# Encoder layers: gated FFNs around attention with a spatial gating branch

A Trainium2 kernel in raw Bass, and a series of changes to it. Each change is traced through the code, then its result is given.

The kernel keeps two 128-token tiles in `xs` and runs `DEPTH` layers, each a gated FFN, a mixer with attention and spatial gating, and a second FFN. SP streams weights in units of 2048 columns into three raw slots; ScalarE rounds each unit into one of six slots of `w_hi`, and VectorE writes the remainder into `w_lo`. TensorE sums three hi and lo products per weight block in PSUM, while ScalarE and VectorE evacuate the banks and GpSimd computes the inverse root mean squares. Each engine runs its own program. Counted semaphores order them, with thresholds that functions such as `n_used` and `n_x_new` compute from the layer and either the position or the phase, tile and half.

## The inputs

The reference program's inputs, by name, type and shape:

~~~text
x: float32 [1, 256, 1024]
ffn1_norm: float32 [2, 1024]
ffn1_w_in: float32 [2, 1024, 5632]
ffn1_w_out: float32 [2, 2816, 1024]
mix_norm: float32 [2, 1024]
w_mix_in: float32 [2, 1024, 1792]
sgu_norm: float32 [2, 512]
sgu_w: float32 [2, 4, 128, 128]
sgu_b: float32 [2, 4, 128]
q_norm: float32 [2, 64]
k_norm: float32 [2, 64]
sink: float32 [2, 8]
rel_bias: float32 [32, 8]
w_mix_out: float32 [2, 1024, 1024]
ffn2_norm: float32 [2, 1024]
ffn2_w_in: float32 [2, 1024, 5632]
ffn2_w_out: float32 [2, 2816, 1024]
~~~

## The kernel

This version passes the check below. Parts that the changes do not touch are left out, as marked.

~~~python
from contextlib import ExitStack
import numpy as np
import concourse.bass as bass
from concourse import mybir
F32 = mybir.dt.float32
F32R = mybir.dt.float32r
BF16 = mybir.dt.bfloat16
ACT = mybir.ActivationFunctionType
ALU = mybir.AluOpType
AX_X = mybir.AxisListType.X
P = 128
EPS = 1e-6
NEG_INF = -1e30
WINDOW = 128
N_BUCKETS = 32
MAX_DISTANCE = 128
SLOTS = 6
RAW = 3
UNIT = 2048
FC = 256
LAYER_POS = 78
EMPTY = 44
BIAS_AFTER = 6
LAYER_UNITS = LAYER_POS - 1
FFN_BASE = (0, 45)
POS_KV, POS_Q, POS_V, POS_U, POS_OUT = 33, 34, 36, 38, 40
OUT_TILES = (4, 6, 0, 2)
RAW_UNITS = tuple(len([p for p in range(LAYER_POS) if p % RAW == r and p != EMPTY]) for r in range(RAW))
def nth(p):
    return p if p < EMPTY else p - 1
def pos_in(f, c, u):
    return FFN_BASE[f] + (u if c == 0 else 3 * c - 1 + u)
def pos_out(f, c):
    return FFN_BASE[f] + (3 * c + 4 if c < 10 else 32)
def bucket_of(rel):
# ... lines 36 to 41 left out
def runs_of_buckets():
    rel = np.arange(-WINDOW, WINDOW + 1)
    b = bucket_of(rel)
    cuts = [0] + [i for i in range(1, len(b)) if b[i] != b[i - 1]] + [len(b)]
    return [(int(rel[a]), int(rel[z - 1]) + 1, int(b[a])) for a, z in zip(cuts, cuts[1:])]
FILLS = ["ws", "k0", "q0", "k1", "q1", "p0a", "p0b", "p1a", "p1b", "p2a", "p2b", "o0", "p3a", "p3b", "a0", "o1", "a1"]
BY_ACT = [n for n in FILLS if not n.endswith("b")]
BY_DVE = [n for n in FILLS if n.endswith("b") or n[0] in "oa"]
PROJ = ["KV", "Q", "V", "U"]
TAKEN = ["KV0", "Q0", "KV1", "Q1", "V0", "V1", "U0", "U1"]
NORMED = ["K0", "Q0", "K1", "Q1", "V0", "V1"]
def encoder(nc, x, ffn1_norm, ffn1_w_in, ffn1_w_out, mix_norm, w_mix_in, sgu_norm, sgu_w, sgu_b,
            q_norm, k_norm, sink, rel_bias, w_mix_out, ffn2_norm, ffn2_w_in, ffn2_w_out, out):
    _, S, D = x.shape
    DEPTH = ffn1_w_in.shape[0]
    DFF = ffn1_w_out.shape[1]
    NCH = DFF // FC
    MIX_A = sgu_norm.shape[1]
    NG = sgu_w.shape[1]
    HD = q_norm.shape[1]
    NH = sink.shape[1]
    KT = D // P
# ... lines 64 to 70 left out
    RELS = 2 * S - 1
    bias_rows = nc.dram_tensor("bias_rows", (NH, P, RELS), F32, kind="Internal").ap()
    with ExitStack() as ctx:
        def sb(name, shape, dt=F32):
            return ctx.enter_context(nc.sbuf_tensor(name, shape, dt))
        def bank(name):
            return ctx.enter_context(nc.psum_tensor(name, [P, 512], F32))
        def sem(name):
            return ctx.enter_context(nc.semaphore(name))
# ... lines 80 to 90 left out
        sc = sb("sc", [P, 2, 4, S])
        xg = sc[:, 0, :, :].rearrange("p (a b) n -> p a (b n)", a=2)
        bias = sb("bias", [P, NH, 3 * P])
        qs = sb("qs", [P, 2, MIX_A])
        kv = sb("kv", [P, 2, 4 * HD])
        kd = sb("kd", [P, 2, 2, P])
        qT = sb("qT", [P, 2, 4, P])
        kT = sb("kT", [P, 2, S])
        gv = sb("gv", [P, 2, MIX_A])
        wsT = sb("wsT", [P, NG * P])
        o = sb("o", [P, NH * HD])
        sq = sb("sq", [P, MIX_A])
        ws = sb("ws", [P, NG, P])
        sgain = sb("sgain", [P, MIX_A])
        sinks = sb("sinks", [P, NH])
        ident = sb("ident", [P, P])
        NROW = 60
# ... lines 108 to 110 left out
        G_Q, G_K, G_B = 3 * KT, 3 * KT + 1, 3 * KT + 2
# ... lines 112 to 126 left out
        U = [bank("U0"), bank("U1")]
        acc = [[bank("C0"), bank("C1")], [bank("D0"), bank("D1")]]
        C0, C1 = acc[0]
        TR = [bank("TR0"), bank("TR1")]
        PROJ_BANK = {"KV0": U[0], "KV1": U[1], "Q0": C0, "Q1": C1, "V0": U[0], "V1": U[1],
                     "U0": acc[1][0], "U1": U[0]}
        PV, SG = acc[1][1], U[1]
# ... lines 134 to 151 left out
        silu_done = sem("silu_done")
        h_done = sem("h_done")
        hT_psum = sem("hT_psum")
        hT_hi_done = sem("hT_hi_done")
        hT_lo_done = sem("hT_lo_done")
        acc_ready = sem("acc_ready")
        x_new = sem("x_new")
        xT_psum = sem("xT_psum")
        xg_done = sem("xg_done")
        xT_hi_done = sem("xT_hi_done")
        xT_lo_done = sem("xT_lo_done")
        ms_done = sem("ms_done")
        inv_done = sem("inv_done")
# ... lines 165 to 186 left out
        def n_unit(L, p, j=0):
            return L * LAYER_UNITS + j * 6 + (nth(p) + 1)
        def n_used(L, p, j=0):
            return L * LAYER_UNITS + j * 6 + (SLOTS + nth(p) + 1)
        def n_slot_free(L, p, j=0):
            if p < SLOTS:
                return L * LAYER_UNITS + (p + 1)
            return n_used(L, p - SLOTS if p - SLOTS != EMPTY else p - 2 * SLOTS, j)
        def n_raw_free(L, p, j=0):
            if p < RAW:
                return L * LAYER_UNITS + (p + 1)
            q = p - RAW if p - RAW != EMPTY else p - 2 * RAW
            return L * LAYER_UNITS + j * 6 + (RAW + nth(q) + 1)
        def n_loaded(L, p, j=0):
            k = p // RAW - (1 if p > EMPTY and p % RAW == EMPTY % RAW else 0)
            return L * (32 * RAW_UNITS[p % RAW]) + j * 64 + 32 * (k + 1)
        def n_ffn(L, f, c, t, j=0):
            return L * (4 * NCH) + j * 4 + (2 * NCH * f + 2 * c + t + 1)
        def n_gu(L, f, c, j=0):
            return L * (2 * NCH) + j * 2 + (NCH * f + c + 1)
        def n_tran(L, q, t, half):
            return L * 12 + (4 * q + 2 * t + half + 1)
        def n_x_new(L, ph, t, half):
            return L * 12 + (4 * (ph + 1) + 2 * t + half + 1)
        def n_inv(L, q, t):
            return L * 6 + (2 * q + t + 1)
        def n_of(L, names, name):
            return L * len(names) + (names.index(name) + 1)
        block = ctx.enter_context(nc.Block())
        @block.sync
        def _(sp):
            def load(L, p, parts, j=0):
# ... lines 219 to 221 left out
                for d, s in parts(dst):
                    sp.dma_start(d, s).then_inc(unit_loaded[p % RAW], 16)
            def load_in(L, f, c, u, j=0):
                def parts(dst):
                    d = dst.rearrange("p (k g n) -> p k g n", k=4, g=2)
                    for g in range(2):
                        cols = bass.ds(j * (2 * FC) + (g * DFF + c * FC), FC)
                        yield d[:, :, g, :], w_in[f][bass.ds(L, 1), :, 4 * u:4 * u + 4, cols][0]
                load(L, pos_in(f, c, u), parts, j)
            def load_out(L, f, c, j=0):
                def parts(dst):
                    for kk in range(2):
                        yield (dst[:, kk * D:(kk + 1) * D],
                               w_out[f][bass.ds(L, 1), :, bass.ds(j * 4 + (2 * c + kk), 1), :][0, :, 0, :])
                load(L, pos_out(f, c), parts, j)
            def load_mix(L, p, col, width, k0):
                def parts(dst):
                    n = UNIT // width // 2
                    d = dst.rearrange("p (k n) -> p k n", n=width)
                    for i in range(2):
                        yield (d[:, i * n:(i + 1) * n, :],
                               mix_in[bass.ds(L, 1), :, k0 + i * n:k0 + (i + 1) * n, col:col + width][0])
                load(L, p, parts)
            def load_mix_out(L, i):
                def parts(dst):
                    for kk in range(2):
                        yield dst[:, kk * D:(kk + 1) * D], mix_out[bass.ds(L, 1), :, OUT_TILES[i] + kk, :][0]
                load(L, POS_OUT + i, parts)
            def ffn_weights(L, f):
                def chunk(c, j=0):
                    load_in(L, f, c + 1, 0, j)
                    load_in(L, f, c + 1, 1, j)
                    load_out(L, f, c, j)
                chunk(0)
                with sp.Fori(0, 4) as j:
                    chunk(1, j)
                    chunk(2, j)
                chunk(9)
                load_out(L, f, 10)
            for t in range(2):
                sp.dma_start(xs[:, t, :], x_tiles[t]).then_inc(x_loaded[t], 16)
                load_in(0, 0, 0, t)
            with sp.Fori(0, DEPTH) as L:
                ffn_weights(L, 0)
                load_mix(L, POS_KV, 3 * MIX_A, 4 * HD, 0)
                for i, (p, col) in enumerate([(POS_Q, 2 * MIX_A), (POS_V, MIX_A), (POS_U, 0)]):
                    for u in range(2):
                        load_mix(L, p + u, col, MIX_A, 4 * u)
# ... lines 270 to 279 left out
            for t in range(2):
                for half in range(2):
                    sp.wait_ge(x_new, n_x_new(DEPTH - 1, 2, t, half))
                    cols = slice(half * 512, (half + 1) * 512)
                    sp.dma_start(out_tiles[t][:, cols], xs[:, t, cols]).then_inc(stored, 16)
            sp.wait_ge(stored, 64)
        @block.gpsimd
        def _(pool):
            steps = 0
            def step(ins, L=0, count=True):
                nonlocal steps
                steps += 1
                ins.then_inc(pool_step, 1)
                pool.wait_ge(pool_step, L * per_layer + steps)
# ... lines 294 to 298 left out
            for r0, v in ((48, q_norm), (50, k_norm)):
                pool.dma_start(rows[r0:r0 + 2, :].rearrange("l (a d) -> l a d", a=2),
                               v.unsqueeze(1).to_broadcast([DEPTH, 2, HD])).then_inc(head_rows_loaded, 16)
            pool.dma_start(rows[52:60, :], sgu_b.rearrange("l g p -> (l g) p")).then_inc(head_rows_loaded, 16)
            step(pool.memset(brow, NEG_INF))
            pool.wait_ge(rb_loaded, 16)
# ... lines 305 to 308 left out
            def rsqrt(L, dst, src, tmp, n, width):
                pool.sem_inc(turns_pool, 1)
                step(pool.tensor_scalar(tmp, src, 1.0 / n, EPS, ALU.mult, ALU.add), L)
                return pool.tensor_tensor(dst, tmp, mhalf[:, 0:width], ALU.pow)
            def inverse_rms(L, q, t):
                pool.wait_ge(ms_done, n_inv(L, q, t))
                rsqrt(L, inv[:, t:t + 1], ms[:, t:t + 1], mean[:, 30 + t:31 + t], D, 1).then_inc(inv_done, 1)
# ... lines 316 to 320 left out
            def norm(L, name, c0, groups, n):
                pool.wait_ge(sums_done, n_of(L, NORMED, name))
                return rsqrt(L, rstd[:, c0:c0 + groups], sums[:, c0:c0 + groups], mean[:, c0:c0 + groups], n, groups)
# ... lines 324 to 334 left out
            with pool.Fori(0, DEPTH) as L:
                pool.wait_ge(units_used, L * LAYER_UNITS + SLOTS)
                pool.dma_start(ws[:, :, :], sgu_w.rearrange("l g p q -> l p g q")[bass.ds(L, 1)][0]).then_inc(mix_params, 16)
                pool.dma_start(sgain[:, :], sgu_norm[bass.ds(L, 1), :].partition_broadcast(P)[:, 0, :]).then_inc(mix_params, 16)
# ... lines 339 to 341 left out
                for t in range(2):
# ... lines 343 to 347 left out
                    pool.tensor_tensor(qv, qv, rstd[:, 4 + 8 * t:12 + 8 * t].unsqueeze(2).to_broadcast([P, NH, HD]),
                                       ALU.mult).then_inc(q_normed, 1)
                pool.wait_ge(mix_params, L * 48 + 48)
                for t in range(2):
# ... lines 352 to 354 left out
                    step(pool.tensor_tensor(vv, vv, rstd[:, 20 + 4 * t:24 + 4 * t].unsqueeze(2).to_broadcast([P, NG, P]),
                                            ALU.mult), L)
                    pool.tensor_tensor(gv[:, t, :], gv[:, t, :], sgain[:, :], ALU.mult).then_inc(v_normed, 1)
                for q in (2, 3):
                    inverse_rms(L, q, 0)
                    inverse_rms(L, q, 1)
                assert steps - first == per_layer, steps - first
        @block.scalar
        def _(act):
            def split(L, p, j=0):
                act.wait_ge(unit_loaded[p % RAW], n_loaded(L, p, j))
                act.wait_ge(units_used, n_slot_free(L, p, j))
                a = 0
                if p == 0:
                    a = UNIT // 2
                    act.activation(w_hi[:, 0, 0:a], raw[:, 0, 0:a], ACT.Copy).then_inc(half_hi, 1)
                act.activation(w_hi[:, p % SLOTS, a:], raw[:, p % RAW, a:], ACT.Copy).then_inc(hi_ready, 1)
            def silu(L, f, c, t, j=0):
                if t == 0:
                    act.wait_ge(gu_ready, n_gu(L, f, c, j))
                else:
                    act.wait_ge(units_used, n_used(L, pos_in(f, c, 1), j))
                if c == 0:
                    act.wait_ge(inv_done, n_inv(L, 2 * f, t))
                else:
                    act.wait_ge(h_done, n_ffn(L, f, c - 1, t, j))
                act.activation(gate[:, t, :], U[t][:, 0:FC], ACT.Silu, scale=inv[:, t:t + 1]).then_inc(silu_done, 1)
            def take_hT(L, f, c, t, j=0):
                act.wait_ge(hT_psum, n_ffn(L, f, c, t, j))
                act.activation(hT_hi[:, c % 2, :, t * P:(t + 1) * P],
                               TR[t][:, 0:FC].rearrange("p (k n) -> p k n", k=2), ACT.Copy).then_inc(hT_hi_done, 1)
            def sum_squares(L, ph, t):
                if ph < 0:
                    act.wait_ge(x_loaded[t], 16)
                else:
                    act.wait_ge(x_new, n_x_new(L, ph, t, 1))
                if ph >= 0 or t == 1:
                    act.wait_ge(ms_done, n_inv(L, ph + 1, t) - 1)
                act.activation(sq[:, :].bitcast(BF16), xs[:, t, :], ACT.Square, accum_out=ms[:, t:t + 1]).then_inc(ms_done, 1)
            def take_xT(L, q, t):
                for half in range(2):
                    act.wait_ge(xg_done, n_tran(L, q, t, half))
                    act.activation(xT_hi[:, 4 * half:4 * half + 4, t * P:(t + 1) * P],
                                   xg[:, half, :].rearrange("p (k n) -> p k n", k=4), ACT.Copy).then_inc(xT_hi_done, 1)
            def ffn(L, f, after):
                def chunk(c, j=0):
                    if c > 0:
                        silu(L, f, c - 1, 1, j)
                    split(L, pos_in(f, c + 1, 0), j)
                    if c > 0:
                        take_hT(L, f, c - 1, 0, j)
                        take_hT(L, f, c - 1, 1, j)
                    silu(L, f, c, 0, j)
                    split(L, pos_in(f, c + 1, 1), j)
                    split(L, pos_out(f, c), j)
                chunk(0)
                with act.Fori(0, 4) as j:
                    chunk(1, j)
                    chunk(2, j)
                chunk(9)
                silu(L, f, 9, 1)
                split(L, pos_out(f, 10))
                take_hT(L, f, 9, 0)
                take_hT(L, f, 9, 1)
                silu(L, f, 10, 0)
                if after is None:
                    with act.If(L < DEPTH - 1):
                        split(L + 1, 0)
                        split(L + 1, 1)
                else:
                    for p in after[0:2]:
                        split(L, p)
                silu(L, f, 10, 1)
                take_hT(L, f, 10, 0)
                if after is not None:
                    split(L, after[2])
                take_hT(L, f, 10, 1)
                sum_squares(L, 2 * f, 0)
                take_xT(L, 2 * f + 1, 0)
                sum_squares(L, 2 * f, 1)
            def take(L, name, dst, func, width):
                t = int(name[-1])
                if t == 0:
                    act.wait_ge(proj_ready, n_of(L, PROJ, name[:-1]))
                else:
                    last = {"KV": POS_KV, "Q": POS_Q + 1, "V": POS_V + 1, "U": POS_U + 1}[name[:-1]]
                    act.wait_ge(units_used, n_used(L, last))
                if name[:-1] == "KV":
                    act.wait_ge(inv_done, n_inv(L, 1, t))
                act.activation(dst, PROJ_BANK[name][:, 0:width], func, scale=inv[:, t:t + 1]).then_inc(proj_taken, 1)
            def evacuate(L, name, dst, width=512, scale=1.0):
                n = FILLS.index(name)
                act.wait_ge(tr_filled, n_of(L, FILLS, name))
                src = TR[n % 2][:, 0:width]
                if len(dst.shape) == 3:
                    src = src.rearrange("p (k n) -> p k n", k=dst.shape[1])
                act.activation(dst, src, ACT.Copy, scale=scale).then_inc(tr_act, 1)
            def exps(L, r):
                t, half = divmod(r, 2)
                act.wait_ge(scores_biased, L * 4 + (r + 1))
                for i in range(4):
                    c = t * NH + 4 * half + i
                    act.activation(sc[:, r % 2, i, :], sc[:, r % 2, i, :], ACT.Exp, bias=nmx[:, c:c + 1],
                                   accum_out=den[:, c:c + 1])
                c = t * NH + 4 * half
                act.activation(esink[:, c:c + 4], sd[:, c:c + 4], ACT.Exp).then_inc(probs_ready, 1)
            act.dma_start(rows[0:2 * KT, :], ffn1_norm.rearrange("l (k p) -> (l k) p", p=P)).then_inc(gain_loaded, 16)
            with nc.allow_non_contiguous_dma(reason="256 numbers, once"):
                act.dma_start(rb[:, :], rel_bias.rearrange("b h -> h b")).then_inc(rb_loaded, 16)
            for r0, v in ((16, mix_norm), (32, ffn2_norm)):
                act.dma_start(rows[r0:r0 + 2 * KT, :], v.rearrange("l (k p) -> (l k) p", p=P)).then_inc(rows_loaded, 16)
            sum_squares(0, -1, 0)
            take_xT(0, 0, 0)
            split(0, 0)
            sum_squares(0, -1, 1)
            split(0, 1)
            with act.Fori(0, DEPTH) as L:
                take_xT(L, 0, 1)
                ffn(L, 0, [POS_KV, POS_Q, POS_Q + 1])
                take_xT(L, 1, 1)
                take(L, "KV0", kv[:, 0, :], ACT.Copy, 4 * HD)
                split(L, POS_V)
                take(L, "Q0", qs[:, 0, :], ACT.Copy, MIX_A)
                evacuate(L, "ws", wsT[:, :])
                split(L, POS_V + 1)
                take(L, "KV1", kv[:, 1, :], ACT.Copy, 4 * HD)
                split(L, POS_U)
                evacuate(L, "k0", kT[:, :, 0:P], 2 * P, gcur[:, G_K:G_K + 1])
                take(L, "Q1", qs[:, 1, :], ACT.Copy, MIX_A)
                evacuate(L, "q0", qT[:, 0, :, :], 512, gcur[:, G_Q:G_Q + 1])
                split(L, POS_U + 1)
                evacuate(L, "k1", kT[:, :, P:2 * P], 2 * P, gcur[:, G_K:G_K + 1])
                evacuate(L, "q1", qT[:, 1, :, :], 512, gcur[:, G_Q:G_Q + 1])
                split(L, POS_OUT)
                exps(L, 0)
                exps(L, 1)
                evacuate(L, "p0a", pT[:, 0, :])
                take(L, "V0", gv[:, 0, :], ACT.Gelu_apprx_tanh, MIX_A)
                take(L, "V1", gv[:, 1, :], ACT.Gelu_apprx_tanh, MIX_A)
# ... lines 494 to 515 left out
        def _(dve):
            steps = 0
            per_layer = 0
            def step(ins, L=0):
                nonlocal steps
                steps += 1
                ins.then_inc(dve_step, 1)
                dve.wait_ge(dve_step, L * per_layer + steps)
            def split(L, p, j=0):
                a = 0
                if p == 0:
                    a = UNIT // 2
                    dve.wait_ge(half_hi, L + 1)
                    dve.tensor_tensor(w_lo[:, 0, 0:a], raw[:, 0, 0:a], w_hi[:, 0, 0:a].bitcast(F32),
                                      ALU.subtract).then_inc(half_lo, 1)
                dve.wait_ge(hi_ready, n_unit(L, p, j))
                dve.tensor_tensor(w_lo[:, p % SLOTS, a:], raw[:, p % RAW, a:], w_hi[:, p % SLOTS, a:].bitcast(F32),
                                  ALU.subtract).then_inc(lo_ready, 1)
            def mul(L, f, c, t, j=0):
                dve.wait_ge(silu_done, n_ffn(L, f, c, t, j))
                dve.scalar_tensor_tensor(out=h[:, t, :], in0=U[t][:, FC:2 * FC], scalar=inv[:, t:t + 1],
                                         in1=gate[:, t, :], op0=ALU.mult, op1=ALU.mult).then_inc(h_done, 1)
            def take_hT(L, f, c, t, j=0):
                dve.wait_ge(hT_hi_done, n_ffn(L, f, c, t, j))
                cols = slice(t * P, (t + 1) * P)
                dve.tensor_tensor(hT_lo[:, c % 2, :, cols], TR[t][:, 0:FC].rearrange("p (k n) -> p k n", k=2),
                                  hT_hi[:, c % 2, :, cols].bitcast(F32), ALU.subtract).then_inc(hT_lo_done, 1)
            def residual(L, ph, t):
                if t == 0:
                    dve.wait_ge(acc_ready, L * 3 + (ph + 1))
                else:
                    dve.wait_ge(units_used, n_used(L, POS_OUT + 3 if ph == 1 else pos_out(ph // 2, 10)))
                for half in range(2):
                    xh = xs[:, t, half * 512:(half + 1) * 512]
                    dve.scalar_tensor_tensor(out=xh, in0=acc[t][half][:, :], scalar=1.0 if ph == 1 else 0.5, in1=xh,
                                             op0=ALU.mult, op1=ALU.add).then_inc(x_new, 1)
            def take_xT(L, q, t):
                g0 = {0: 2 * KT, 1: 0, 2: KT, 3: 2 * KT}[q]
                for half in range(2):
                    dve.wait_ge(xT_psum, n_tran(L, q, t, half))
                    gain = gcur[:, g0 + 4 * half:g0 + 4 * half + 4].unsqueeze(2).to_broadcast([P, 4, P])
                    dve.tensor_tensor(xg[:, half, :].rearrange("p (k n) -> p k n", k=4),
                                      TR[half][:, :].rearrange("p (k n) -> p k n", k=4), gain, ALU.mult).then_inc(xg_done, 1)
                for half in range(2):
                    dve.wait_ge(xT_hi_done, n_tran(L, q, t, half))
                    ks, cols = slice(4 * half, 4 * half + 4), slice(t * P, (t + 1) * P)
                    dve.tensor_tensor(xT_lo[:, ks, cols], xg[:, half, :].rearrange("p (k n) -> p k n", k=4),
                                      xT_hi[:, ks, cols].bitcast(F32), ALU.subtract).then_inc(xT_lo_done, 1)
            def layer_gains(L):
                for c, src in ((0, 2 * KT), (KT, 4 * KT), (2 * KT, KT)):
# ... lines 566 to 569 left out
            def ffn(L, f, after):
                def chunk(c, j=0):
                    if c > 0:
                        mul(L, f, c - 1, 1, j)
                    split(L, pos_in(f, c + 1, 0), j)
                    if c > 0:
                        take_hT(L, f, c - 1, 0, j)
                        take_hT(L, f, c - 1, 1, j)
                    else:
                        dve.wait_ge(inv_done, n_inv(L, 2 * f, 1))
                    mul(L, f, c, 0, j)
                    split(L, pos_in(f, c + 1, 1), j)
                    split(L, pos_out(f, c), j)
                chunk(0)
                with dve.Fori(0, 4) as j:
                    chunk(1, j)
                    chunk(2, j)
                if f == 0:
                    layer_gains(L)
                chunk(9)
                mul(L, f, 9, 1)
                split(L, pos_out(f, 10))
                take_hT(L, f, 9, 0)
                take_hT(L, f, 9, 1)
                mul(L, f, 10, 0)
                if after is None:
                    with dve.If(L < DEPTH - 1):
                        split(L + 1, 0)
                        split(L + 1, 1)
                else:
                    for p in after[0:2]:
                        split(L, p)
                mul(L, f, 10, 1)
                take_hT(L, f, 10, 0)
                if after is not None:
                    split(L, after[2])
                take_hT(L, f, 10, 1)
                residual(L, 2 * f, 0)
                take_xT(L, 2 * f + 1, 0)
                residual(L, 2 * f, 1)
            def sum_of(L, name, c0, groups, n):
                dve.wait_ge(sq_done, n_of(L, NORMED, name))
                dve.tensor_reduce(sums[:, c0:c0 + groups], sq[:, 0:groups * n].rearrange("p (g n) -> p g n", g=groups),
                                  AX_X, ALU.add).then_inc(sums_done, 1)
            def scale_k(L, t):
                dve.wait_ge(rstd_done, L * 2 + (t + 1))
                for g in range(2):
                    last = dve.tensor_scalar(kd[:, t, g, :].rearrange("p (a d) -> p a d", a=2),
                                             kv[:, t, g * HD:(g + 1) * HD].unsqueeze(1).to_broadcast([P, 2, HD]),
                                             rstd[:, 2 * t + g:2 * t + g + 1], None, ALU.mult)
                last.then_inc(k_normed, 1)
            def biased(L, r):
                t, half = divmod(r, 2)
                dve.wait_ge(scores_ready, L * 4 + (r + 1))
                dve.sem_inc(turns_dve, 1)
                for i in range(4):
                    hh = 4 * half + i
                    c = t * NH + hh
                    ins = dve.tensor_tensor_reduce(
                        sc[:, r % 2, i, :], acc[0][i % 2][:, (i // 2) * S:(i // 2 + 1) * S],
                        bias[:, hh, (1 - t) * P:(1 - t) * P + S], 1.0, sinks[:, hh:hh + 1],
                        ALU.add, ALU.max, mx[:, c:c + 1])
                step(ins, L)
                c = t * NH + 4 * half
                dve.tensor_scalar(nmx[:, c:c + 4], mx[:, c:c + 4], -1.0, None, ALU.mult)
                dve.tensor_tensor(sd[:, c:c + 4], sinks[:, 4 * half:4 * half + 4], mx[:, c:c + 4],
                                  ALU.subtract).then_inc(scores_biased, 1)
            def evacuate(L, name, dst, src_hi=None):
                n = FILLS.index(name)
                if src_hi is None:
                    dve.wait_ge(tr_filled, n_of(L, FILLS, name))
                    dve.tensor_copy(dst, TR[n % 2][:, :]).then_inc(tr_dve, 1)
                else:
                    dve.wait_ge(tr_act, n_of(L, BY_ACT, name))
                    dve.tensor_tensor(dst, TR[n % 2][:, :].rearrange("p (k n) -> p k n", k=4), src_hi.bitcast(F32),
                                      ALU.subtract).then_inc(tr_dve, 1)
            def attended(L, t):
                cs = slice(t * NH, (t + 1) * NH)
                dve.wait_ge(probs_ready, L * 4 + (2 * t + 2))
                step(dve.tensor_tensor(dtot[:, cs], den[:, cs], esink[:, cs], ALU.add), L)
                step(dve.reciprocal(rden[:, cs], dtot[:, cs]), L)
                dve.wait_ge(pv_ready, L * 4 + (2 * t + 2))
                dve.tensor_tensor(o[:, :].rearrange("p (h d) -> p h d", h=NH),
                                  PV[:, :].rearrange("p (h d) -> p h d", h=NH),
                                  rden[:, cs].unsqueeze(2).to_broadcast([P, NH, HD]), ALU.mult).then_inc(o_done, 1)
            def gated(L, t):
                dve.wait_ge(sg_ready, L * 2 + (t + 1))
                dve.wait_ge(proj_taken, n_of(L, TAKEN, f"U{t}"))
                for g in range(NG):
                    cols = slice(g * P, (g + 1) * P)
                    last = dve.scalar_tensor_tensor(out=qs[:, t, cols], in0=SG[:, cols], scalar=gcur[:, G_B + g:G_B + g + 1],
                                                    in1=qs[:, t, cols], op0=ALU.add, op1=ALU.mult)
                last.then_inc(a_done, 1)
            dve.memset(mx[:, :], 0.0).then_inc(units_used, SLOTS)
            dve.sem_inc(lo_ready, RAW)
            dve.wait_ge(rows_T, 1)
            step(dve.tensor_copy(gall[:, 0:2 * KT], TR[0][:, 0:2 * KT]))
            step(dve.tensor_copy(gcur[:, 2 * KT:3 * KT], gall[:, 0:KT]))
            dve.sem_inc(gain_taken, 1)
            take_xT(0, 0, 0)
            split(0, 0)
            dve.wait_ge(rows_T, 2)
            step(dve.tensor_copy(gall[:, 2 * KT:NROW], C0[:, 2 * KT:NROW]))
            dve.wait_ge(x_loaded[0], 16)
            dve.wait_ge(x_loaded[1], 16)
            dve.sem_inc(x_new, 4)
            split(0, 1)
            first = steps
            per_layer = 1 + 4 + 4
            with dve.Fori(0, DEPTH) as L:
                take_xT(L, 0, 1)
                ffn(L, 0, [POS_KV, POS_Q, POS_Q + 1])
                take_xT(L, 1, 1)
                sum_of(L, "K0", 0, 2, HD)
                split(L, POS_V)
                scale_k(L, 0)
                sum_of(L, "Q0", 4, NH, HD)
                split(L, POS_V + 1)
                sum_of(L, "K1", 2, 2, HD)
                split(L, POS_U)
                scale_k(L, 1)
                sum_of(L, "Q1", 12, NH, HD)
                split(L, POS_U + 1)
                dve.wait_ge(mix_params, L * 48 + 48)
                dve.wait_ge(bias_loaded, 16 * NH)
                biased(L, 0)
                split(L, POS_OUT)
                biased(L, 1)
                evacuate(L, "p0b", pT[:, 1, :])
                biased(L, 2)
# ... lines 700 to 725 left out
        def _(pe):
            def split_ready(L, p, j=0):
                pe.wait_ge(lo_ready, L * LAYER_UNITS + j * 6 + (RAW + nth(p) + 1))
            def products(outs, x_hi, x_lo, slot, cols, start, stop):
                for out_, c in zip(outs, cols):
                    pe.matmul(out_, x_hi, w_hi[:, slot, c], start=start, stop=False)
                    pe.matmul(out_, x_hi, w_lo[:, slot, c], start=False, stop=False)
                for out_, c in zip(outs, cols):
                    last = pe.matmul(out_, x_lo, w_hi[:, slot, c], start=False, stop=stop)
                return last
            def project(L, p, t, u, dst, width, j=0):
                if p == 0:
                    pe.wait_ge(half_lo, L + 1)
                else:
                    split_ready(L, p, j)
                n = UNIT // width
                for kk in range(n):
                    if p == 0 and kk == n // 2:
                        split_ready(L, p, j)
                    k = n * u + kk
                    last = products([dst], xT_hi[:, k, t * P:(t + 1) * P], xT_lo[:, k, t * P:(t + 1) * P], p % SLOTS,
                                    [slice(kk * width, (kk + 1) * width)], k == 0, k == KT - 1)
                if t == 1:
                    last.then_inc(units_used, 1)
                return last
            def sum_out(L, p, t, lhs_hi, lhs_lo, start, stop, j=0):
# ... lines 752 to 756 left out
                if t == 1:
                    last.then_inc(units_used, 1)
                return last
            def transpose_x(L, q, t):
                for half in range(2):
                    for i in range(4):
                        k = 4 * half + i
                        last = pe.transpose(TR[half][:, i * P:(i + 1) * P], xs[:, t, k * P:(k + 1) * P], ident[:, :])
                    last.then_inc(xT_psum, 1)
            def ffn(L, f):
# ... lines 767 to 774 left out
                def transpose_h(c, t, j=0):
# ... lines 776 to 778 left out
                    last.then_inc(hT_psum, 1)
                def leave(c, t, j=0):
                    pe.wait_ge(hT_lo_done, n_ffn(L, f, c, t, j))
                    cols = slice(t * P, (t + 1) * P)
                    last = sum_out(L, pos_out(f, c), t, lambda kk: hT_hi[:, c % 2, kk, cols],
                                   lambda kk: hT_lo[:, c % 2, kk, cols], c == 0, c == NCH - 1, j)
                    if t == 0 and c == NCH - 1:
                        last.then_inc(acc_ready, 1)
                enter(0, 0, 0)
                if f == 1:
                    pe.wait_ge(x_new, n_x_new(L, 1, 1, 1))
                else:
                    pe.wait_ge(x_new, n_x_new(L, -1, 1, 1))
                pe.wait_ge(xg_done, n_tran(L, 2 * f, 0, 1))
                transpose_x(L, 2 * f, 1)
                enter(0, 0, 1)
                enter(0, 1, 0)
                enter(0, 1, 1)
                def chunk(c, j=0):
                    enter(c, 0, 0, j)
                    enter(c, 0, 1, j)
                    transpose_h(c - 1, 0, j)
                    transpose_h(c - 1, 1, j)
                    enter(c, 1, 0, j)
                    enter(c, 1, 1, j)
                    leave(c - 1, 0, j)
                    leave(c - 1, 1, j)
# ... lines 806 to 819 left out
                leave(10, 0)
                transpose_h(10, 1)
                leave(9, 1)
                pe.wait_ge(x_new, n_x_new(L, 2 * f, 0, 1))
                pe.wait_ge(hT_lo_done, n_ffn(L, f, 10, 1))
                transpose_x(L, 2 * f + 1, 0)
                leave(10, 1)
            def fill(L, name, blocks):
                n = FILLS.index(name)
                if n >= 2:
                    before = FILLS[n - 2]
                    if before in BY_DVE:
                        pe.wait_ge(tr_dve, n_of(L, BY_DVE, before))
                    else:
                        pe.wait_ge(tr_act, n_of(L, BY_ACT, before))
                else:
                    pe.wait_ge(xg_done, n_tran(L, 1, 1, n))
                for i, b in enumerate(blocks):
                    last = pe.transpose(TR[n % 2][:, i * P:(i + 1) * P], b, ident[:, :])
                last.then_inc(tr_filled, 1)
            def scores(L, r):
                t, half = divmod(r, 2)
                if r > 0:
                    pe.wait_ge(scores_biased, L * 4 + r)
                for i in range(4):
                    pair, rows_ = 2 * half + i // 2, slice((i % 2) * HD, (i % 2 + 1) * HD)
                    last = pe.matmul(acc[0][i % 2][:, (i // 2) * S:(i // 2 + 1) * S], qT[rows_, t, pair, :],
                                     kT[rows_, half, :], start=True, stop=True)
                last.then_inc(scores_ready, 1)
            def probs_T(L, r):
                pe.wait_ge(probs_ready, L * 4 + (r + 1))
                for part in range(2):
                    fill(L, f"p{r}{'ab'[part]}", [sc[:, r % 2, 2 * part + i, b * P:(b + 1) * P]
                                                  for i in range(2) for b in range(2)])
            def weighted(L, r):
                t, half = divmod(r, 2)
                pe.wait_ge(tr_act, n_of(L, BY_ACT, f"p{r}a"))
                pe.wait_ge(tr_dve, n_of(L, BY_DVE, f"p{r}b"))
                for i in range(4):
                    hh = 4 * half + i
# ... lines 860 to 870 left out
            def tiles(v, t):
                return [v[:, t, i * P:(i + 1) * P] for i in range(4)]
            def mix_out_of(L, i, t):
                cols = slice(t * P, (t + 1) * P)
                return sum_out(L, POS_OUT + i, t, lambda kk: xT_hi[:, OUT_TILES[i] + kk, cols],
                               lambda kk: xT_lo[:, OUT_TILES[i] + kk, cols], i == 0, i == 3)
            def warm_up(n):
                for _ in range(n):
                    pe.matmul(C1[:, 0:P], ident[:, :], ident[:, :], start=True, stop=True)
            pe.wait_ge(consts_ready, 1)
            warm_up(6)
            pe.wait_ge(gain_loaded, 16)
            pe.transpose(TR[0][:, 0:2 * KT], rows[0:2 * KT, :], ident[0:2 * KT, 0:2 * KT]).then_inc(rows_T, 1)
            pe.wait_ge(gain_taken, 1)
            pe.wait_ge(x_loaded[0], 16)
            transpose_x(0, 0, 0)
            pe.wait_ge(rows_loaded, 16 * 2)
            pe.wait_ge(head_rows_loaded, 16 * 3)
            pe.transpose(C0[:, 0:NROW], rows, ident[0:NROW, 0:NROW]).then_inc(rows_T, 1)
            warm_up(6)
            with pe.Fori(0, DEPTH) as L:
                ffn(L, 0)
                pe.wait_ge(xT_lo_done, n_tran(L, 1, 0, 1))
                project(L, POS_KV, 0, 0, U[0][:, 0:4 * HD], 4 * HD).then_inc(proj_ready, 1)
                pe.wait_ge(x_new, n_x_new(L, 0, 1, 1))
                pe.wait_ge(xg_done, n_tran(L, 1, 0, 1))
                transpose_x(L, 1, 1)
                project(L, POS_Q, 0, 0, C0[:, :], MIX_A)
                pe.wait_ge(mix_params, L * 48 + 48)
                fill(L, "ws", [ws[:, g, :] for g in range(NG)])
                project(L, POS_Q + 1, 0, 1, C0[:, :], MIX_A).then_inc(proj_ready, 1)
                pe.wait_ge(xT_lo_done, n_tran(L, 1, 1, 1))
                project(L, POS_KV, 1, 0, U[1][:, 0:4 * HD], 4 * HD)
# ... lines 904 to 908 left out
                fill(L, "q0", tiles(qs, 0))
                pe.wait_ge(proj_taken, n_of(L, TAKEN, "KV0"))
                project(L, POS_V, 0, 0, U[0][:, :], MIX_A)
                pe.wait_ge(k_normed, L * 2 + 2)
                fill(L, "k1", [kd[:, 1, g, :] for g in range(2)])
                project(L, POS_V + 1, 0, 1, U[0][:, :], MIX_A).then_inc(proj_ready, 1)
                pe.wait_ge(tr_act, n_of(L, BY_ACT, "k1"))
                pe.wait_ge(proj_taken, n_of(L, TAKEN, "Q1"))
                scores(L, 0)
                pe.wait_ge(q_normed, L * 2 + 2)
                fill(L, "q1", tiles(qs, 1))
                project(L, POS_V, 1, 0, U[1][:, :], MIX_A)
                pe.wait_ge(tr_act, n_of(L, BY_ACT, "q1"))
                scores(L, 1)
                project(L, POS_V + 1, 1, 1, U[1][:, :], MIX_A)
                probs_T(L, 0)
                scores(L, 2)
                project(L, POS_U, 0, 0, acc[1][0][:, :], MIX_A)
                weighted(L, 0)
                probs_T(L, 1)
                scores(L, 3)
                project(L, POS_U + 1, 0, 1, acc[1][0][:, :], MIX_A).then_inc(proj_ready, 1)
                weighted(L, 1)
                pe.wait_ge(proj_taken, n_of(L, TAKEN, "V1"))
                spatial(L, 0)
                probs_T(L, 2)
# ... lines 935 to 944 left out
                pe.wait_ge(scores_biased, L * 4 + 4)
                pe.wait_ge(tr_dve, n_of(L, BY_DVE, "o0"))
                mix_out_of(L, 0, 0)
                pe.wait_ge(o_done, L * 2 + 2)
# ... lines 949 to 951 left out
                fill(L, "a1", tiles(qs, 1))
                pe.wait_ge(tr_dve, n_of(L, BY_DVE, "a0"))
                mix_out_of(L, 2, 0)
                mix_out_of(L, 3, 0).then_inc(acc_ready, 1)
                pe.wait_ge(tr_dve, n_of(L, BY_DVE, "o1"))
                mix_out_of(L, 0, 1)
                mix_out_of(L, 1, 1)
                pe.wait_ge(tr_dve, n_of(L, BY_DVE, "a1"))
                mix_out_of(L, 2, 1)
                pe.wait_ge(x_new, n_x_new(L, 1, 0, 1))
# ... lines 962 to 964 left out
_INS = ["x", "ffn1_norm", "ffn1_w_in", "ffn1_w_out", "mix_norm", "w_mix_in", "sgu_norm", "sgu_w", "sgu_b",
        "q_norm", "k_norm", "sink", "rel_bias", "w_mix_out", "ffn2_norm", "ffn2_w_in", "ffn2_w_out"]
def kernel(**inputs):
# ... lines 968 to 973 left out
    for name in _INS:
        a = _np.ascontiguousarray(inputs[name])
        arrays[f"in_{name}_dram"] = a
        args.append(nc.dram_tensor(f"in_{name}_dram", a.shape, _mybir.dt.from_np(a.dtype), kind="ExternalInput").ap())
    args.append(nc.dram_tensor("out_0_dram", arrays["in_x_dram"].shape, _mybir.dt.float32, kind="ExternalOutput").ap())
# ... lines 979 to 982 left out
~~~

## The check

Each version is built for the chip and then run in the instruction-level simulator with its race detector on. The run must end, and the outputs must be finite and agree with the reference within bounds. A version can fail by a data race (a PSUM bank conflict among them), a semaphore race, a deadlock, NaN or inf, wrong values, a read of memory that it has not written, or a refusal by the build. The simulator fills memory that was never written with NaN and refuses most reads of bytes that still belong to an earlier tile.

## Change 1, to the kernel above

~~~diff
--- before.py
+++ after.py
@@ -155,6 +155,7 @@
         hT_hi_done = sem("hT_hi_done")
         hT_lo_done = sem("hT_lo_done")
         acc_ready = sem("acc_ready")
+        half_sum = sem("half_sum")
         x_new = sem("x_new")
         xT_psum = sem("xT_psum")
         xg_done = sem("xg_done")
@@ -258,9 +259,10 @@
                     chunk(2, j)
                 chunk(9)
                 load_out(L, f, 10)
-            for t in range(2):
-                sp.dma_start(xs[:, t, :], x_tiles[t]).then_inc(x_loaded[t], 16)
-                load_in(0, 0, 0, t)
+            sp.dma_start(xs[:, 0, :], x_tiles[0]).then_inc(x_loaded[0], 16)
+            load_in(0, 0, 0, 0)
+            load_in(0, 0, 0, 1)
+            sp.dma_start(xs[:, 1, :], x_tiles[1]).then_inc(x_loaded[1], 16)
             with sp.Fori(0, DEPTH) as L:
                 ffn_weights(L, 0)
                 load_mix(L, POS_KV, 3 * MIX_A, 4 * HD, 0)
@@ -365,9 +367,9 @@
                 act.wait_ge(unit_loaded[p % RAW], n_loaded(L, p, j))
                 act.wait_ge(units_used, n_slot_free(L, p, j))
                 a = 0
-                if p == 0:
+                if p < 2:
                     a = UNIT // 2
-                    act.activation(w_hi[:, 0, 0:a], raw[:, 0, 0:a], ACT.Copy).then_inc(half_hi, 1)
+                    act.activation(w_hi[:, p, 0:a], raw[:, p, 0:a], ACT.Copy).then_inc(half_hi, 1)
                 act.activation(w_hi[:, p % SLOTS, a:], raw[:, p % RAW, a:], ACT.Copy).then_inc(hi_ready, 1)
             def silu(L, f, c, t, j=0):
                 if t == 0:
@@ -463,11 +465,11 @@
                 act.dma_start(rb[:, :], rel_bias.rearrange("b h -> h b")).then_inc(rb_loaded, 16)
             for r0, v in ((16, mix_norm), (32, ffn2_norm)):
                 act.dma_start(rows[r0:r0 + 2 * KT, :], v.rearrange("l (k p) -> (l k) p", p=P)).then_inc(rows_loaded, 16)
-            sum_squares(0, -1, 0)
             take_xT(0, 0, 0)
             split(0, 0)
+            split(0, 1)
+            sum_squares(0, -1, 0)
             sum_squares(0, -1, 1)
-            split(0, 1)
             with act.Fori(0, DEPTH) as L:
                 take_xT(L, 0, 1)
                 ffn(L, 0, [POS_KV, POS_Q, POS_Q + 1])
@@ -523,10 +525,10 @@
                 dve.wait_ge(dve_step, L * per_layer + steps)
             def split(L, p, j=0):
                 a = 0
-                if p == 0:
+                if p < 2:
                     a = UNIT // 2
-                    dve.wait_ge(half_hi, L + 1)
-                    dve.tensor_tensor(w_lo[:, 0, 0:a], raw[:, 0, 0:a], w_hi[:, 0, 0:a].bitcast(F32),
+                    dve.wait_ge(half_hi, L * 2 + (p + 1))
+                    dve.tensor_tensor(w_lo[:, p, 0:a], raw[:, p, 0:a], w_hi[:, p, 0:a].bitcast(F32),
                                       ALU.subtract).then_inc(half_lo, 1)
                 dve.wait_ge(hi_ready, n_unit(L, p, j))
                 dve.tensor_tensor(w_lo[:, p % SLOTS, a:], raw[:, p % RAW, a:], w_hi[:, p % SLOTS, a:].bitcast(F32),
@@ -660,19 +662,17 @@
                     last = dve.scalar_tensor_tensor(out=qs[:, t, cols], in0=SG[:, cols], scalar=gcur[:, G_B + g:G_B + g + 1],
                                                     in1=qs[:, t, cols], op0=ALU.add, op1=ALU.mult)
                 last.then_inc(a_done, 1)
+            dve.sem_inc(x_new, 4)
             dve.memset(mx[:, :], 0.0).then_inc(units_used, SLOTS)
             dve.sem_inc(lo_ready, RAW)
             dve.wait_ge(rows_T, 1)
-            step(dve.tensor_copy(gall[:, 0:2 * KT], TR[0][:, 0:2 * KT]))
+            step(dve.tensor_copy(gall[:, 0:2 * KT], C0[:, 0:2 * KT]))
             step(dve.tensor_copy(gcur[:, 2 * KT:3 * KT], gall[:, 0:KT]))
             dve.sem_inc(gain_taken, 1)
             take_xT(0, 0, 0)
             split(0, 0)
             dve.wait_ge(rows_T, 2)
             step(dve.tensor_copy(gall[:, 2 * KT:NROW], C0[:, 2 * KT:NROW]))
-            dve.wait_ge(x_loaded[0], 16)
-            dve.wait_ge(x_loaded[1], 16)
-            dve.sem_inc(x_new, 4)
             split(0, 1)
             first = steps
             per_layer = 1 + 4 + 4
@@ -734,13 +734,13 @@
                     last = pe.matmul(out_, x_lo, w_hi[:, slot, c], start=False, stop=stop)
                 return last
             def project(L, p, t, u, dst, width, j=0):
-                if p == 0:
-                    pe.wait_ge(half_lo, L + 1)
+                if p < 2:
+                    pe.wait_ge(half_lo, L * 2 + (p + 1))
                 else:
                     split_ready(L, p, j)
                 n = UNIT // width
                 for kk in range(n):
-                    if p == 0 and kk == n // 2:
+                    if p < 2 and kk == n // 2:
                         split_ready(L, p, j)
                     k = n * u + kk
                     last = products([dst], xT_hi[:, k, t * P:(t + 1) * P], xT_lo[:, k, t * P:(t + 1) * P], p % SLOTS,
@@ -788,6 +788,7 @@
                 if f == 1:
                     pe.wait_ge(x_new, n_x_new(L, 1, 1, 1))
                 else:
+                    pe.wait_ge(x_loaded[1], 16)
                     pe.wait_ge(x_new, n_x_new(L, -1, 1, 1))
                 pe.wait_ge(xg_done, n_tran(L, 2 * f, 0, 1))
                 transpose_x(L, 2 * f, 1)
@@ -823,7 +824,13 @@
                 pe.wait_ge(x_new, n_x_new(L, 2 * f, 0, 1))
                 pe.wait_ge(hT_lo_done, n_ffn(L, f, 10, 1))
                 transpose_x(L, 2 * f + 1, 0)
-                leave(10, 1)
+                split_ready(L, pos_out(f, 10))
+                for n in range(2):
+                    for kk in range(2):
+                        last = products([acc[1][n][:, :]], hT_hi[:, 0, kk, P:2 * P], hT_lo[:, 0, kk, P:2 * P],
+                                        pos_out(f, 10) % SLOTS, [slice(kk * D + n * 512, kk * D + (n + 1) * 512)],
+                                        False, kk == 1)
+                    last.then_inc(half_sum if n == 0 else units_used, 1)
             def fill(L, name, blocks):
                 n = FILLS.index(name)
                 if n >= 2:
@@ -880,12 +887,12 @@
             pe.wait_ge(consts_ready, 1)
             warm_up(6)
             pe.wait_ge(gain_loaded, 16)
-            pe.transpose(TR[0][:, 0:2 * KT], rows[0:2 * KT, :], ident[0:2 * KT, 0:2 * KT]).then_inc(rows_T, 1)
-            pe.wait_ge(gain_taken, 1)
+            pe.transpose(C0[:, 0:2 * KT], rows[0:2 * KT, :], ident[0:2 * KT, 0:2 * KT]).then_inc(rows_T, 1)
             pe.wait_ge(x_loaded[0], 16)
             transpose_x(0, 0, 0)
             pe.wait_ge(rows_loaded, 16 * 2)
             pe.wait_ge(head_rows_loaded, 16 * 3)
+            pe.wait_ge(gain_taken, 1)
             pe.transpose(C0[:, 0:NROW], rows, ident[0:NROW, 0:NROW]).then_inc(rows_T, 1)
             warm_up(6)
             with pe.Fori(0, DEPTH) as L:
~~~

The change splits unit 1 by halves like unit 0, reorders the first loads and sums, moves the gain transpose to `C0`, advances the opening `x_new` increment, and issues the last FFN output sum bank by bank. Two things are to be checked: whether every access to `xs[:, 1, :]` is ordered after `x_loaded[1]`, and whether each `half_hi` and `half_lo` threshold matches two increments per layer.

`sum_squares(0, -1, 1)` waits for `x_loaded[1]` itself. The opening `dve.sem_inc(x_new, 4)` already meets `n_x_new(0, -1, 1, 1)`, which is 4, so in layer 0 the added `pe.wait_ge(x_loaded[1], 16)` orders `transpose_x` after the load. The next writer, `residual(0, 0, 1)`, waits for `units_used` at 39, which TensorE reaches after that wait. VectorE's `chunk(0)` has also waited for `inv_done` at 2, behind ScalarE's sum of squares. Every access to the tile follows its load.

The second FFN starts at position 45, so only positions 0 and 1 satisfy `p < 2`. Each layer splits them once, 0 before 1. ScalarE therefore raises `half_hi` to 1 and 2, then to 3 and 4; VectorE waits for `L * 2 + (p + 1)` and adds one to `half_lo` each time. TensorE's equal threshold names the same half. Columns from 1024 on begin at `kk == n // 2`, behind `split_ready`.

In `C0`, the second transpose waits for `gain_taken`, which VectorE raises after copying the first.

Verdict: it passes the check.

Result: the version passed the check.

## Change 2, on top of change 1

~~~diff
--- before.py
+++ after.py
@@ -545,9 +545,14 @@
             def residual(L, ph, t):
                 if t == 0:
                     dve.wait_ge(acc_ready, L * 3 + (ph + 1))
-                else:
-                    dve.wait_ge(units_used, n_used(L, POS_OUT + 3 if ph == 1 else pos_out(ph // 2, 10)))
+                elif ph == 1:
+                    dve.wait_ge(units_used, n_used(L, POS_OUT + 3))
+                else:
+                    dve.wait_ge(half_sum, L * 2 + (ph // 2 + 1))
                 for half in range(2):
+                    if t == 1 and half == 1 and ph != 1:
+                        dve.wait_ge(units_used, n_used(L, pos_out(ph // 2, 10)))
+                        dve.sem_inc(turns_dve, 1)
                     xh = xs[:, t, half * 512:(half + 1) * 512]
                     dve.scalar_tensor_tensor(out=xh, in0=acc[t][half][:, :], scalar=1.0 if ph == 1 else 0.5, in1=xh,
                                              op0=ALU.mult, op1=ALU.add).then_inc(x_new, 1)
~~~

The change lets `residual` for the second token tile after either FFN start its first half on `half_sum`, and wait on `units_used` only before its second half. Two things are to be checked: whether `half_sum` at `L * 2 + (ph // 2 + 1)` implies that `acc[1][0]` is complete, and whether the later `units_used` wait orders the read of `acc[1][1]` after its last matmul.

In the closing sum of each FFN, `n == 0` puts six matmuls into `acc[1][0]`, and the sixth carries `half_sum`. Earlier chunks' products for that bank stand before it in TensorE's queue, and the TensorE page of the Trainium skill states that matmuls complete in program order. With two FFNs per layer the count is `L * 2 + 1`, then `L * 2 + 2`, which is the threshold for `ph` 0 and 2. The bank is complete when it is read. The remaining six matmuls write `acc[1][1]`, a different 2 KiB bank, so the read shares no bank with them.

`units_used` starts at 6 and gains one per unit. `pos_out(0, 10)` is 32, so the layer 0 threshold is 39, after 33 units; `pos_out(1, 10)` is 77, giving 83. In both cases the last increment sits on the final matmul of `n == 1`. VectorE takes this wait before its second `scalar_tensor_tensor`, so `acc[1][1]` is finished too. `x_new` still rises once per half, in the same order.

Verdict: it passes the check.

Result: the version passed the check.

## Change 3, on top of change 2

~~~diff
--- before.py
+++ after.py
@@ -745,7 +745,7 @@
                     split_ready(L, p, j)
                 n = UNIT // width
                 for kk in range(n):
-                    if p < 2 and kk == n // 2:
+                    if p == 0 and kk == n // 2:
                         split_ready(L, p, j)
                     k = n * u + kk
                     last = products([dst], xT_hi[:, k, t * P:(t + 1) * P], xT_lo[:, k, t * P:(t + 1) * P], p % SLOTS,
~~~

The change restricts the mid-loop `split_ready` call in `project` to position 0, while position 1 still begins on `half_lo`. Two things are to be checked: whether every matmul on the second half of slot 1 in `w_hi` and `w_lo` is ordered after the `lo_ready` increment for position 1, and whether `half_lo` at `L * 2 + (p + 1)` covers the first half of position `p`.

`project` on position 1 uses `u` = 1 and width 512, so `n` is 4. Its passes 2 and 3 read columns 1024 to 2047 of slot 1, with `k` = 6 and 7. ScalarE writes those columns of `w_hi` in the second `activation` of `split(0, 1)`, which raises `hi_ready`; VectorE then writes the same columns of `w_lo` and raises `lo_ready`.

With `p` = 1, `project` now waits only for `half_lo` at 2 in layer 0. VectorE raises it after subtracting columns 0 to 1023, having waited for `half_hi` at 2, the first of ScalarE's two copies. The second copy is behind neither count. TensorE can therefore reach pass 2 for the first token tile while ScalarE still writes `w_hi`, and the matmul into `U[0]` races with that copy. The matching `w_lo` columns have the same gap.

`half_lo` does cover what it names: positions 0 and 1 raise it to 1 and 2 in layer 0, then to 3 and 4, so `L * 2 + (p + 1)` marks the first half of `p`. The second half of slot 1 is read unordered.

Verdict: it fails with a data race.

Result: the version failed with a data race.

~~~text
RaceCondition: Single-core race (core 0)
READ(w_hi) without proper synchronization with prior op WRITE(w_hi) which is Activation instruction #10, but this READ is only synchronized with Activation instructions through #9.
Prior Instruction I-934 : ACT Activation out=[dt.float32r@w_hi_set+3072:[[12288, 128], [1, 1024]]] in=[dt.float32@raw_set+3072:[[6144, 128], [1, 1024]], 0, 1, 0] func=ActivationFunctionType.Copy  update:S[hi_ready]++1
Current Instruction I-2438 :  PE Matmult out=[dt.float32@U0_set:[[512, 128], [1, 512]]] in=[dt.float32r@w_hi_set+3072:[[12288, 128], [1, 512]], dt.float32r@xT_hi_set+1536:[[2048, 128], [1, 128]]] start_tensor_calc=False stop_tensor_calc=False tile_size=(128, 128) tile_position=(0, 0) 
~~~
